# A change to a kernel

A Trainium2 kernel in Tile. Each change is traced through the code before it is run; then its result is given, and at the end why.

## The inputs

From the reference program:

~~~python
D_MODEL = 1024
BATCH = 1
SEQ = 256
DEPTH = 1
N_META = 16
DN_HEADS = 4
DN_HEAD_DIM = 128
DN_WIDTH = DN_HEADS * DN_HEAD_DIM
DN_CONV = 4
DN_CHUNK = 64
SB_HEADS = 8
SB_HEAD_DIM = 64
SB_WIDTH = SB_HEADS * SB_HEAD_DIM
SB_BLOCK = 128
N_BRANCH = 2
IN_COLS = 4 * DN_WIDTH + 2 * DN_HEADS + 3 * SB_WIDTH + N_BRANCH * D_MODEL
SPLIT_POINTS = [3 * DN_WIDTH, 4 * DN_WIDTH, 4 * DN_WIDTH + DN_HEADS, 4 * DN_WIDTH + 2 * DN_HEADS,
                4 * DN_WIDTH + 2 * DN_HEADS + 3 * SB_WIDTH]
COL_DN_V0 = 2 * DN_WIDTH
COL_SB_V0 = 4 * DN_WIDTH + 2 * DN_HEADS + 2 * SB_WIDTH
N_GROUPS = 4
EXPERTS_PER_GROUP = 8
TOP_K_IN_GROUP = 2
EXPERT_FF = 256
DEEPNORM_ALPHA = (2.0 * DEPTH) ** 0.25
DEEPNORM_BETA = (8.0 * DEPTH) ** -0.25
LN_EPS = 1e-5
RMS_EPS = 1e-6
kernel_name = "hybrid_gdn_stickbreak_hiermoe_block"
~~~

The reference program's inputs, by name, type and shape:

~~~text
x: float32 [1, 256, 1024]
meta_tokens: float32 [16, 1024]
ln_emb_g: float32 [1024]
ln_emb_b: float32 [1024]
w_in: float32 [1, 1024, 5640]
b_gate: float32 [1, 2, 1024]
dn_conv_w: float32 [1, 4, 1536]
dn_a_log: float32 [1, 4]
dn_dt_bias: float32 [1, 4]
dn_norm_g: float32 [1, 128]
w_branch_dn: float32 [1, 512, 1024]
w_branch_sb: float32 [1, 512, 1024]
w_out: float32 [1, 1024, 1024]
ln1_g: float32 [1, 1024]
ln1_b: float32 [1, 1024]
router_group_w: float32 [1, 1024, 4]
router_group_b: float32 [1, 4]
router_expert_w: float32 [1, 4, 1024, 8]
router_expert_b: float32 [1, 4, 8]
expert_w_gate: float32 [1, 4, 8, 1024, 256]
expert_w_up: float32 [1, 4, 8, 1024, 256]
expert_w_down: float32 [1, 4, 8, 256, 1024]
ln2_g: float32 [1, 1024]
ln2_b: float32 [1, 1024]
~~~

## The kernel

This version passes the check below. Parts that the changes do not touch are left out, as marked.

~~~python
# ... lines 1 to 4 stand in the diff
from concourse import mybir
from concourse._compat import with_exitstack
F32 = mybir.dt.float32
F32R = mybir.dt.float32r
BF16 = mybir.dt.bfloat16
I32 = mybir.dt.int32
U32 = mybir.dt.uint32
AF = mybir.ActivationFunctionType
# ... lines 13 to 15 left out
P = 128
D = 1024
KT = 8
NM = 16
NT = 256
L = NM + NT
HD = 4
HS = 8
NG = 4
EG = 8
NE = NG * EG
# ... lines 27 to 72 stand in the diff
NEG = -1.0e30
def f32(ap):
    return ap.bitcast(F32)
def bc(ap, shape):
    return ap.broadcast_to(shape)
def weave(fill, *chains):
    done = [0.0] * len(chains)
    live = [True] * len(chains)
    for _ in fill:
        for i, (g, n) in enumerate(chains):
            done[i] += n
            while live[i] and done[i] >= 1.0:
                done[i] -= 1.0
                live[i] = next(g, "end") != "end"
def drain(g):
    for _ in g:
        pass
@with_exitstack
def block_kernel(ctx: ExitStack, tc: tile.TileContext, io, out, dbg=None):
    nc = tc.nc
    V, A, G, T, S = nc.vector, nc.scalar, nc.gpsimd, nc.tensor, nc.sync
    ctx.enter_context(tc.manual_schedule(engines={mybir.EngineType.Pool}))
    A.preload_act_table_set("silu_and_others")
    const = ctx.enter_context(tc.tile_pool(name="const", bufs=1))
    psp_cm = tc.tile_pool(name="psp", bufs=1, space=PSUM)
    psp = psp_cm.__enter__()
    PB = {"acc": 2, "gd": 3, "sb": 3}
    def ps(tag, name):
        return psp.tile([P, 512], F32, tag=tag, bufs=PB[tag], name=name)
    def v4(t):
# ... lines 103 to 108 stand in the diff
    ht = ht_cm.__enter__()
    pools = {"hx": ctx.enter_context(tc.tile_pool(name="hx", bufs=1, side="right", reuse_waits="tile"))}
# ... lines 111 to 117 stand in the diff
    S.dma_start(xm, io["meta_tokens"])
    S.dma_start(xt[0], io["x"][:P, :])
    A.dma_start(rows[0:8, :], io["ln_emb_g"].rearrange("(r p) -> r p", p=P))
    S.dma_start(xt[1], io["x"][P:, :])
    A.dma_start(rows[8:16, :], io["ln_emb_b"].rearrange("(r p) -> r p", p=P))
    A.dma_start(rows[16:64, :], io["dn_conv_w"].rearrange("j (r p) -> (j r) p", p=P))
    A.dma_start(rows[64:80, :], io["b_gate"].rearrange("j (r p) -> (j r) p", p=P))
    A.dma_start(rows[80:81, :], io["dn_norm_g"].rearrange("(r p) -> r p", p=P))
# ... lines 126 to 135 left out
    ident = const.tile([P, P], F32, name="ident")
    G.memset(ident, 0.0)
    G.affine_select(ident, ident, pattern=[[-1, P]], compare_op=ALU.not_equal, fill=1.0, base=0, channel_multiplier=1)
    one1 = const.tile([P, 1], F32, name="one1")
    V.memset(one1, 1.0)
    half = ht.tile([P, HD], F32, name="half")
    V.memset(half, 0.5)
# ... lines 143 to 146 left out
    G.affine_select(le, le, pattern=[[1, P]], compare_op=ALU.is_ge, fill=0.0, base=0, channel_multiplier=-1)
    gt = ht.tile([P, P], F32, name="gt")
    G.memset(gt, 1.0)
    G.affine_select(gt, gt, pattern=[[-1, P]], compare_op=ALU.is_gt, fill=0.0, base=0, channel_multiplier=1)
# ... lines 151 to 154 left out
        G.affine_select(t, t, pattern=[[-b, n // b], [0, b]], compare_op=ALU.is_ge, fill=0.0, base=0, channel_multiplier=1)
        G.affine_select(t, t, pattern=[[b, n // b], [0, b]], compare_op=ALU.is_ge, fill=0.0, base=b - 1, channel_multiplier=-1)
# ... lines 157 to 185 left out
    T.transpose(ptr[:, :NROW], rows[:NROW, :], ident[:NROW, :NROW])
    cols = ht.tile([P, NROW], F32, name="cols")
    A.copy(cols, ptr[:, :NROW])
# ... lines 189 to 193 left out
    hTh = ht.tile([P, KT, L], F32R, name="hTh")
    hTl = ht.tile([P, KT, L], F32R, name="hTl")
    for k in range(KT):
        pt = ps("gd" if k % 2 else "sb", f"pt{k}")
        for xa, n, c0 in ((xt[0], P, NM), (xm, NM, 0), (xt[1], P, NM + P)):
            T.transpose(pt[:, c0:c0 + n], xa[:n, k * P:(k + 1) * P], ident[:n, :n])
        hf = x0.tile([P, L], F32, name=f"hf{k}", tag="hf", bufs=3)
        if k % 4:
            A.activation(hf, pt[:, :L], AF.Identity, bias=bcol(k), scale=gcol(k))
            V.tensor_copy(hTh[:, k, :], hf)
        else:
            V.tensor_scalar(hf, pt[:, :L], gcol(k), bcol(k), op0=ALU.mult, op1=ALU.add)
            A.copy(hTh[:, k, :], hf)
        V.tensor_sub(hTl[:, k, :], hf, f32(hTh[:, k, :]))
    x0_cm.__exit__(None, None, None)
    gs_cm = tc.tile_pool(name="gs", bufs=1, reuse_waits="tile")
    mx = gs_cm.__enter__()
    wring = []
# ... lines 212 to 220 stand in the diff
        return wh, wl
    def mm3(pt, lh, ll, rh, rl, first, last):
        T.matmul(pt, lh, rh, start=first, stop=False)
        T.matmul(pt, lh, rl, start=False, stop=False)
        T.matmul(pt, ll, rh, start=False, stop=last)
    w_in = io["w_in"].rearrange("(k p) c -> p k c", p=P)
    todo, split = [], []
    def columns(c0, n, n0, use):
        todo.extend((c0 + j * P, n0, use, j) for j in range(n // P))
    def project(n):
        for _ in range(n):
            i = project.i
            while len(split) < min(i + WB, len(todo)):
                c = todo[len(split)][0]
                split.append(load_split(w_in[:, :, c:c + P], f"in{c}", sub=V if len(split) in DVE_SUB else G))
            c, n0, use, j = todo[i]
            wh, wl = split[i]
            pt = ps("sb" if i % 2 and i < 16 else "acc", f"pj{c}")
            for k in range(KT):
                mm3(pt[:, n0:L], wh[:, k, :], wl[:, k, :], hTh[:, k, n0:], hTl[:, k, n0:], k == 0, k == KT - 1)
            use(pt, j)
            project.i += 1
            yield
# ... lines 244 to 247 left out
    idb = const.tile([P, P], BF16, name="idb")
# ... lines 249 to 255 left out
        G.affine_select(hsel, hsel, pattern=[[-16, HD]], compare_op=ALU.is_ge, fill=0.0, base=0, channel_multiplier=1)
        G.affine_select(hsel, hsel, pattern=[[16, HD]], compare_op=ALU.is_ge, fill=0.0, base=15, channel_multiplier=-1)
# ... lines 258 to 263 left out
        G.tensor_scalar(negu, gt, NEG, None, op0=ALU.mult)
# ... lines 265 to 275 left out
        G.affine_select(n2, n2, pattern=[[-1, P]], compare_op=ALU.not_equal, fill=1.0, base=0, channel_multiplier=1)
# ... lines 277 to 293 left out
    odT = [br.tile([P, HD, NT], F32R, name=f"od{n}") for n in "hl"]
# ... lines 295 to 300 left out
    osT = [br.tile([P, 4, NT], F32R, name=f"os{n}") for n in "hl"]
# ... lines 302 to 309 left out
    def sv_use(pt, j):
# ... lines 311 to 315 left out
        cs = slice(j * P, (j + 1) * P)
# ... lines 317 to 393 left out
        V.scalar_tensor_tensor(poly, poly, 1.0, zz, op0=ALU.add, op1=ALU.mult)
        V.tensor_scalar_mul(poly, poly, 2.0)
        V.scalar_tensor_tensor(poly, aa, 0.0, poly, op0=ALU.max, op1=ALU.add)
# ... lines 397 to 405 left out
    def invert(n, nh, mtf, name, box):
        bufs = 1 if n == 64 else 2
# ... lines 408 to 423 left out
        while b <= top:
# ... lines 425 to 430 left out
            py = pst(f"y{b}")
# ... lines 432 to 456 left out
    def meta(box):
# ... lines 458 to 467 left out
        sm = mx.tile([64, 1], F32, name="sm")
# ... lines 469 to 474 left out
        V.tensor_scalar(coef4, hsel, coefm, None, op0=ALU.mult)
# ... lines 476 to 558 left out
        V.tensor_scalar(rq, rq, RMS_EPS, float(P), op0=ALU.add, op1=ALU.mult)
        G.tensor_tensor(rq, rq, mhalf, op=ALU.pow)
# ... lines 561 to 613 left out
        G.tensor_tensor(sso, sso, mhalf, op=ALU.pow)
# ... lines 615 to 621 left out
        of = mx.tile([P, HD, P], F32, name=f"of{c}", tag="gtmp", bufs=2)
# ... lines 623 to 628 left out
    def both(a, b):
        live = [a, b]
# ... lines 631 to 643 left out
    def stick_breaking():
        for j in range(4):
            po = ps("sb", f"po{j}")
            for e in range(2):
# ... lines 648 to 662 left out
                two = lambda t, o: t[:, o:o + 2 * N0].rearrange("p (c n) -> p c n", c=2)[:, :, :NM]
# ... lines 664 to 686 left out
    def parameter_rows():
        for _ in range(8):
# ... lines 689 to 697 left out
        for i, nm in enumerate(("ln1_g", "ln1_b", "ln2_g", "ln2_b", "ln_emb_g", "ln_emb_b")):
            for r in (0, 32):
                S.dma_start(lnr[r + 4 * i:r + 4 * i + 4, :], io[nm].rearrange("(n c) -> n c", n=4))
        V.tensor_scalar(lnr, lnr, asc, None, op0=ALU.mult)
        A.copy(sel, self_)
        A.copy(RB[:24], lnr[:24])
        A.copy(lnh[32:], lnr[32:])
        V.tensor_sub(RB[32:], lnr[32:], f32(lnh[32:]))
    def row(pt, i, n, start, stop):
        for q in range(2):
            c = 4 * i + 2 * n + q
            T.matmul(pt[:, q * NT:(q + 1) * NT], bc(sel[:, c:c + 1], [56, P]), RB, start=start, stop=stop)
    dn = delta_net()
    sbr = stick_breaking()
    next(dn)
    weave(project(8), (mk, 1.5), (dn, 0.8))
    weave(project(8), (dn, 0.8))
    v_there.append(True)
    weave(project(4), (dn, 1.0))
    wr = glp.tile([P, 512], F32, name="wr", tag="gl", bufs=1)[:, :KT * (NG + NE)].rearrange("p (k c) -> p k c", k=KT)
    S.dma_start(wr[:, :, :NG], io["router_group_w"].rearrange("(k p) c -> p k c", p=P))
    for g in range(NG):
        S.dma_start(wr[:, :, NG + g * EG:NG + (g + 1) * EG], io["router_expert_w"][g].rearrange("(k p) e -> p k e", p=P))
    weave(project(20), (dn, 1.0), (sbr, 1.0), (parameter_rows(), 1.0))
    drain(dn)
    drain(sbr)
    gs_cm.__exit__(None, None, None)
    ht_cm.__exit__(None, None, None)
# ... lines 726 to 762 stand in the diff
    mgT = [tl.tile([P, KT, NT], F32R, name=f"mg{n}") for n in "hl"]
    stream, ahead = [], []
    for f in range(0, KT, 2):
        for nm in ("w_branch_dn", "w_branch_sb"):
            stream.append((io[nm][:, f * P:(f + 2) * P].rearrange("(k p) c -> p k c", p=P), f"{nm}{f}"))
    for n in range(2):
        for k in range(0, KT, 2):
            stream.append((io["w_out"][k * P:(k + 2) * P, n * 512:(n + 1) * 512].rearrange("(k p) c -> p k c", p=P), f"o{n}{k}"))
    def weights(i):
        while len(ahead) < min(i + WB, 13):
            src, name = stream[len(ahead)]
            ahead.append(load_split(src, name, sub=G if len(ahead) in POOL_SUB else V))
        return ahead[i]
    ln1r = tl.tile([2 * KT, P], F32, name="ln1r")
    S.dma_start(ln1r[:KT, :], io["ln1_g"].rearrange("(r p) -> r p", p=P))
    S.dma_start(ln1r[KT:, :], io["ln1_b"].rearrange("(r p) -> r p", p=P))
# ... lines 779 to 783 left out
    def router():
        S.dma_start(bias[:, :NG], io["router_group_b"].partition_broadcast(P))
        S.dma_start(bias[:, NG:], io["router_expert_b"].partition_broadcast(P))
        S.dma_start(g1, io["ln1_g"].rearrange("(p k) -> p k", k=KT))
        S.dma_start(b1, io["ln1_b"].rearrange("(p k) -> p k", k=KT))
# ... lines 789 to 796 left out
        T.matmul(pws, bc(one1, [P, P]), wrk, start=True, stop=True)
# ... lines 798 to 808 left out
    for f in range(0, KT, 2):
        ws = [(weights(f), odT), (weights(f + 1), osT)]
        for j in range(2):
            cs = slice(j * P, (j + 1) * P)
# ... lines 813 to 830 left out
    xn_cm = tc.tile_pool(name="xn", bufs=1, reuse_waits="tile")
    xn = ctx.enter_context(xn_cm)
    wo_cm = tc.tile_pool(name="wo", bufs=1, reuse_waits="tile")
    wo = wo_cm.__enter__()
    h1 = xt
    lg = keep.tile([P, 2, NG + NE], F32, name="lg")
    hv = [h1[t].rearrange("p (q k) -> p k q", k=KT) for t in range(2)]
    st1 = [keep.tile([P, 2, 6], F32, name=f"st1{i}") for i in range(2)]
    xnh, xnl = [], []
    spill = nc.dram_tensor("spill", (NT, D), F32).ap()
    def logits_half(t, n):
        pt = ps("sb", f"h1T{t}{n}")
        for k in range(4):
            T.transpose(pt[:, k * P:(k + 1) * P], h1[t][:, (4 * n + k) * P:(4 * n + k + 1) * P], ident)
        h1T = tl.tile([P, 4, P], F32, name=f"h1T{t}{n}", tag="gb", bufs=2)
        for i, cp in enumerate((V.tensor_copy, A.copy)):
            cp(h1T[:, 2 * i:2 * i + 2, :], pt[:, i * NT:(i + 1) * NT].rearrange("p (k t) -> p k t", k=2))
        plg = plgs[t]
        for k in range(4):
            T.matmul(plg, h1T[:, k, :], wr[:, 4 * n + k, :], start=n + k == 0, stop=n == 1 and k == 3)
    def scale_residual(t):
        G.tensor_tensor(h1[t], h1[t], g1s, op=ALU.mult)
    def logits(t, pool):
# ... lines 854 to 860 stand in the diff
        V.tensor_mul(nmr, nmu, r)
        V.scalar_tensor_tensor(lg[:, t], wsum, nmu, plgs[t], op0=ALU.mult, op1=ALU.add)
        V.scalar_tensor_tensor(lg[:, t], lg[:, t], r, bias, op0=ALU.mult, op1=ALU.add)
# ... lines 864 to 870 stand in the diff
    desc = keep.tile([P, EG], F32, name="desc")
    G.iota(desc, [[-1, EG]], base=EG, channel_multiplier=0, allow_small_or_imprecise_dtypes=True)
    gm, dm = (keep.tile([P, 2, 1], F32, name=f"r_{n}") for n in ("gm", "dm"))
    AA = keep.tile([P, 2, 2, NE], F32, name="AA")
    asb = keep.tile([P, 2, NE], BF16, name="asb")
    def route(t):
        def s_(name, n=NG * EG):
            return keep.tile([P, n], F32, name=f"{name}{t}", tag=f"r{name}", bufs=1)
        gl, el = lg[:, t, :NG], lg[:, t, NG:].rearrange("p (g e) -> p g e", g=NG)
        v3 = lambda x: x.rearrange("p (g e) -> p g e", g=NG)
        d3 = bc(desc[:, None, :], [P, NG, EG])
        x3 = lambda m: bc(m[:, :, None], [P, NG, EG])
        V.tensor_reduce(gm[:, t, :], gl, axis=AX.X, op=ALU.max)
        a, b, og = s_("ga", NG), s_("gb", 1), s_("go", NG)
        V.scalar_tensor_tensor(a, gl, gm[:, t, :], desc[:, :NG], op0=ALU.is_equal, op1=ALU.mult)
        V.tensor_reduce(b, a, axis=AX.X, op=ALU.max)
        V.tensor_scalar(og, a, b, None, op0=ALU.is_equal)
        x, ms = el, []
        for i in range(2):
            m, a, b, o = s_(f"m{i}", NG), s_("a"), s_("b", NG), s_("o")
            V.tensor_reduce(m, x, axis=AX.X, op=ALU.max)
            V.tensor_tensor(v3(a), x, x3(m), op=ALU.is_equal)
            V.tensor_tensor(v3(a), v3(a), d3, op=ALU.mult)
            V.tensor_reduce(b, v3(a), axis=AX.X, op=ALU.max)
            V.tensor_tensor(v3(o), v3(a), x3(b), op=ALU.is_equal)
            V.tensor_tensor(v3(AA[:, i, t, :]), v3(o), x3(og), op=ALU.mult)
            ms.append(m)
            if i == 0:
                x = v3(s_("x"))
                V.scalar_tensor_tensor(x, v3(o), NEG, el, op0=ALU.mult, op1=ALU.add)
        V.tensor_add(asb[:, t, :], AA[:, 0, t, :], AA[:, 1, t, :])
# ... lines 902 to 931 stand in the diff
                row(pt, 0, i, True, True)
                A.copy(g1s[:, i * 512:(i + 1) * 512], pt)
        steps = [(t, i) for t in range(2) for i in range(4)] if n else [(t, i) for i in range(4) for t in range(2)]
        for t, i in steps:
            wh, wl = ws[i] if n else weights(8 + i)
            ts_ = slice(t * P, (t + 1) * P)
            for k in range(2):
                kk = 2 * i + k
                mm3(pts[t], mgT[0][:, kk, ts_], mgT[1][:, kk, ts_], wh[:, k, :], wl[:, k, :], kk == 0, kk == KT - 1)
            if i == 3:
                V.scalar_tensor_tensor(h1[t][:, ns], h1[t][:, ns], ALPHA, pts[t], op0=ALU.mult, op1=ALU.add)
                V.bn_stats(st1[t][:, n, :], h1[t][:, ns])
                if n == 0:
                    logits_half(t, 0)
                elif t == 0:
                    logits(t, xn)
    wo_cm.__exit__(None, None, None)
    mo = ctx.enter_context(tc.tile_pool(name="mo", bufs=1, reuse_waits="tile"))
    rt_cm = tc.tile_pool(name="rt", bufs=1, reuse_waits="tile")
    rt = rt_cm.__enter__()
    oneb = rt.tile([P, P], BF16, name="oneb")
    G.memset(oneb, 1.0)
    offs = rt.tile([P, 1 + NE], F32, name="offs")
# ... lines 955 to 969 stand in the diff
    G.iota(smod[CAP:], [[0, 1]], base=0, channel_multiplier=1, allow_small_or_imprecise_dtypes=True)
    gl = lg[:, :, :NG]
    def warm_up(src, n, name):
        pwm = pm("g", name)
        for _ in range(n):
            T.matmul(pwm[:src.shape[1], :P], src, ident, start=True, stop=True)
    warm_up(lg.rearrange("p t c -> p (t c)"), NW1, "pwm1")
    def r2(name, n=1):
        return rt.tile([P, 2, n], F32, name=name)
    pr = pm("y", "pr")
# ... lines 980 to 984 left out
    rkc = rt.tile([P, 3, NE], F32, name="rkc")
    V.tensor_scalar_min(rkc[:, 2, :], pr[:, 2 * NE:3 * NE], float(CAP))
# ... lines 987 to 989 left out
    cnt = rt.tile([1, NE], F32, name="cnt")
    A.copy(cnt, pr[:1, 2 * NE:3 * NE])
    V.tensor_tensor_scan(offs[:, 1:], bc(one1, [P, NE]), rkc[:, 2, :], 1.0, op0=ALU.mult, op1=ALU.add)
    pos = rt.tile([P, 2, NE], F32, name="pos")
    V.tensor_add(pos, rk, bc(offs[:, None, :NE], [P, 2, NE]))
    V.scalar_tensor_tensor(pos, rk, float(CAP), pos, op0=ALU.is_lt, op1=ALU.mult)
    q2, psel = rt.tile([P, 2, 2, NE], F32, name="q2"), rt.tile([P, 2, 2], F32, name="psel")
    V.tensor_mul(q2, AA, bc(pos[:, None, :, :], [P, 2, 2, NE]))
    V.tensor_reduce(psel, q2, axis=AX.X, op=ALU.add)
    xp = ctx.enter_context(tc.tile_pool(name="xp", bufs=1, side="right", reuse_waits="tile"))
    XS = xp.tile([P, KT, NSLOT + CAP], F32, name="XS")
    XA = f32(lt.tile([P, 1024], F32R, name="XA", tag="wr2").rearrange("p (k s) -> p k s", k=KT))
    S2 = lt.tile([P, 1024], F32R, name="S2", tag="wr1").rearrange("p (t s) -> p t s", t=2)
    S1 = [S2[:, t, :] for t in range(2)]
    px = {}
    def gather(c, k, tag):
        pt = px[c, k] = pm(tag, f"px{c}{k}").rearrange("p (k s) -> p k s", k=2)
        for i in range(2):
            for t in range(2):
                s_ = S1[t][:, c * NT:(c + 1) * NT]
                T.matmul(pt[:, i, :], xnh[t][:, k + i, :], s_, start=t == 0, stop=False)
                T.matmul(pt[:, i, :], xnl[t][:, k + i, :], s_, start=False, stop=t == 1)
    def affine(dst, src, k, eng):
        if eng is A:
            A.activation(dst, src, AF.Identity, bias=b1[:, k:k + 1], scale=g1[:, k:k + 1])
        else:
            eng.tensor_scalar(dst, src, g1[:, k:k + 1], b1[:, k:k + 1], op0=ALU.mult, op1=ALU.add)
    for c in range(2):
        cs_ = slice(c * NT, (c + 1) * NT)
        for t in range(2):
            s_ = S1[t][:, cs_]
            V.tensor_scalar(s_, iot[:, cs_], psel[:, 0, t:t + 1], None, op0=ALU.is_equal)
            V.scalar_tensor_tensor(s_, iot[:, cs_], psel[:, 1, t:t + 1], f32(s_), op0=ALU.is_equal, op1=ALU.add)
        for k in range(0, KT, 2):
            gather(c, k, ("g", "g", "t", "y")[k // 2] if c else f"y{k // 4}{k // 2 % 2}")
            if c == 0:
                for i in range(2):
                    affine(XA[:, k + i, :], px[c, k][:, i, :2 * CAP], k + i, A if i else V)
# ... lines 1028 to 1046 stand in the diff
    cmax = rt.tile([1, 1], F32, name="cmax")
    V.tensor_reduce(cmax, cnt, axis=AX.X, op=ALU.max)
    cmi = mo.tile([1, 1], I32, name="cmi")
    V.tensor_copy(cmi, cmax)
    mrk = mo.tile([P, 2, NE], BF16, name="mrk")
    t0 = rt.tile([P, 2, NE], F32, name="mrk0")
    V.scalar_tensor_tensor(t0, rk, 1.0, asb, op0=ALU.add, op1=ALU.mult)
    V.tensor_scalar_add(mrk, t0, -1.0)
    rkT = mo.tile([NE, NT], BF16, name="rkT")
    ge, gp = r2("ge", NG), r2("gp")
    V.tensor_sub(ge, gl, bc(gm, [P, 2, NG]))
    A.activation(ge, ge, AF.Sigmoid, scale=-1.0)
    V.reciprocal(ge, ge)
    V.tensor_scalar_add(ge, ge, -1.0)
    V.tensor_reduce(gp, ge, axis=AX.X, op=ALU.add)
    V.reciprocal(gp, gp)
    CW = []
    for i in range(2):
        w_ = r2(f"w{i}")
        A.activation(w_, dm, AF.Sigmoid, scale=(1.0, -1.0)[i])
        V.tensor_mul(w_, w_, gp)
        c = mo.tile([P, 2, NE], F32, name=f"cw{i}")
        V.tensor_mul(c, AA[:, i], bc(w_, [P, 2, NE]))
        CW.append(c)
    A.activation(rt.tile([P, 2, 1], F32, name="warmed"), dm, AF.Silu)
    cov = mo.tile([P, 2, NE], F32, name="cov")
    V.tensor_add(cov, CW[0], CW[1])
    V.scalar_tensor_tensor(cov, rk, float(CAP), cov, op0=ALU.is_ge, op1=ALU.mult)
    rhs = glp.tile([P, 512], F32, name="rh", tag="gl", bufs=1).rearrange("p (i s) -> p i s", i=4)
    for i in range(2):
        q, a = rt.tile([P, 2, NE], F32, name=f"qr{i}"), r2(f"rs{i}")
        V.scalar_tensor_tensor(q, rk, 1.0, AA[:, i], op0=ALU.add, op1=ALU.mult)
        V.tensor_reduce(a, q, axis=AX.X, op=ALU.add)
        for t in range(2):
            V.tensor_scalar(rhs[:, 2 * i + t, :].rearrange("p (a s) -> p a s", a=2), bc(iot[:, None, :CAP], [P, 2, CAP]), a[:, t, :], None, op0=ALU.is_equal)
# ... lines 1082 to 1181 stand in the diff
    def overflow(t, hT, ow):
        S.dma_start(ow[:, :1024], spill[t * P:(t + 1) * P, :])
        for k4 in range(2):
            pt = pm("g", f"opt{t}{k4}")
            for k in range(4):
                T.transpose(pt[:, k * P:(k + 1) * P], ow[:, :1024].rearrange("p (q k) -> p k q", k=KT)[:, 4 * k4 + k, :], ident)
            for k in range(4):
                affine(hT[:, 4 * k4 + k, :], pt[:, k * P:(k + 1) * P], 4 * k4 + k, V)
        with tc.For_i(0, NE, 1) as e:
            one = bass.ds(e, 1)
            V.tensor_copy(occ, cov[:, t, one])
            og = pm("g", f"og{t}")
            for k2 in range(0, KT, 2):
                ogu = ow[:, :1024].rearrange("p (i k f) -> p i k f", k=2, i=2)
                for i, nm in enumerate(("expert_w_gate", "expert_w_up")):
# ... lines 1197 to 1203 stand in the diff
            pt = pm("t", f"ot{t}")
            for r in range(2):
                T.transpose(pt[:, r * P:(r + 1) * P], oh.rearrange("p (q r) -> p r q", r=2)[:, r, :], ident)
            oT = oo[:, FF:].rearrange("p (a b) -> p a b", a=2)
            A.copy(oT.rearrange("p a b -> p (a b)"), pt[:, :NT])
            for n in range(2):
                cs_ = slice(n * 512, (n + 1) * 512)
                odn = ow[:, 1024:].rearrange("p (r d) -> p r d", r=2)
                S.dma_start(odn, io["expert_w_down"][one].rearrange("o (p r) d -> p (o r) d", r=2)[:, :, cs_])
# ... lines 1213 to 1266 stand in the diff
        row(pt, i, n, True, True)
        A.copy((g2, b2)[i - 2][:, n * 512:(n + 1) * 512], pt)
    ms.__exit__(None, None, None)
# ... lines 1270 to 1273 left out
    mv2, nm2, rs2, nr2 = (const.tile([P, 2, w], F32, name=f"{n}2") for n, w in (("mv", 2), ("nm", 1), ("rs", 1), ("nr", 1)))
    for t in range(2):
        V.bn_aggr(mv2[:, t, :], st2[t])
    G.tensor_scalar(rs2, mv2[:, :, 1:2], LN_EPS, None, op0=ALU.add)
# ... lines 1278 to 1284 stand in the diff
    nmu, r, nmr = norm[1]
    V.tensor_mul(nmr, nmu, r)
    A.activation(o, y[t][n], AF.Identity, bias=nmr, scale=r)
# ... lines 1288 to 1290 left out
    for o, ns, t, n in (quarter(0, 0), quarter(0, 1), quarter(1, 0)):
        V.scalar_tensor_tensor(o, y[t][n], norm[t][0], g2[:, ns], op0=ALU.add, op1=ALU.mult)
        V.scalar_tensor_tensor(o, o, norm[t][1], b2[:, ns], op0=ALU.mult, op1=ALU.add)
        S.dma_start(out[t * P:(t + 1) * P, ns], o)
_SHAPES = {
    "x": (NT, D), "meta_tokens": (NM, D), "ln_emb_g": (D,), "ln_emb_b": (D,), "w_in": (D, 5640), "b_gate": (2, D),
    "dn_conv_w": (4, 1536), "dn_a_log": (HD,), "dn_dt_bias": (HD,), "dn_norm_g": (P,), "w_branch_dn": (512, D),
    "w_branch_sb": (512, D), "w_out": (D, D), "ln1_g": (D,), "ln1_b": (D,), "router_group_w": (D, NG),
    "router_group_b": (NG,), "router_expert_w": (NG, D, EG), "router_expert_b": (NE,),
    "expert_w_gate": (NE, D, FF), "expert_w_up": (NE, D, FF), "expert_w_down": (NE, FF, D), "ln2_g": (D,), "ln2_b": (D,),
}
def kernel(**inputs):
    import numpy as np
    import concourse.bacc as bacc
    from concourse.bass_utils import run_bass_kernel_spmd
    nc = bacc.Bacc("TRN2", target_bir_lowering=False, num_devices=1, dynamic_dma_scratch_size=1024)
    arrays, io = {}, {}
    for name, shape in _SHAPES.items():
        a = np.ascontiguousarray(np.asarray(inputs[name]).reshape(shape))
        arrays[name] = a
        io[name] = nc.dram_tensor(name, shape, mybir.dt.from_np(a.dtype), kind="ExternalInput").ap()
# ... lines 1312 to 1316 left out
~~~

## The check

Each version is built for the chip and then run in the instruction-level simulator with its race detector on. The run must end, and the outputs must be finite and agree with the reference within bounds. A version can fail by a data race, a semaphore race, a deadlock, NaN or inf, wrong values, a read of memory that it has not written, or a refusal by the build. The simulator fills memory that was never written with NaN and refuses most reads of bytes that still belong to an earlier tile. Tile gives a tile its slot at its first write; tiles of one tag take their slots in the order in which the code first writes them, while other ready work may be reordered; a deadlock over slots is found when the kernel is built.

## Change 1, to the kernel above

~~~diff
--- before.py
+++ after.py
@@ -1,4 +1,3 @@
-import itertools
 from contextlib import ExitStack
 import concourse.bass as bass
 import concourse.tile as tile
@@ -27,46 +26,17 @@
 FF = 256
 CAP = 64
 NSLOT = 2 * NT
-EXU = 11
-EXE = 2
-EXL = 2
-EXD = 2
-ND = 2
-HXU = 20
+GU_EX, DN_EX = 4, 3
+GU_EE, GU_MP = 2, 1
 WB = 3
 WR = 3
 DVE_SUB = (6, 8, 10)
-OVJ = 15
 NW1 = 10
 POOL_SUB = (1, 3)
 POOL_ADD = ()
 RT_AT = 2
 XR_AT = (0, 6)
 NW2 = 12
-SEQ = [(k, int(s), *(e or [""])) for k, s, *e in (w.split(":") for w in (
-    "L5:-1 sc:1 ch00:-1 ch01:-1 cl13:0:D gl0:0 cl00:-1:D ch02:-1 G13:0 cl01:-1:P gs0:0 dl10:1:D yh0:1 R2:0 gl1:0 G00:-1 L0:-3 yl0:1 ch03:-1 "
-    "xh1:-1 G01:-1 R3:-31 sA0:1 cl02:-1:D ch10:-1 D10:1 gs1:0 si:0 ch11:-1 D11:1 cl03:-1:D xl1:-1 L1:-3 G02:-1 R1:-50 L2:-3 sB0:1 ch12:-1 "
-    "cl10:-1:D dh00:0 cl11:-1:D L3:-3 sr:0 G03:-1 xh0:-2 sm:0 G10:-1 yh1:1 cl12:-1:D tu:0 dl00:0:D yl1:1 ph:0 G11:-1 G12:-1 sA1:1 sB1:1 pl:0 "
-    "D00:0 L4:-2 dh10:0 ch13:-1 xl0:-2 R0:-1 D01:0 "
-).split())]
-PLACE = {k: float(p) for k, p in (w.split(":") for w in (
-    "D10.0:1.2720 G00.0:-2.5096 G01.0:-1.6996 G02.0:-1.6796 G03.0:-1.5096 G10.0:-0.7696 G11.0:-0.7292 G12.0:-0.6292 G13.0:-0.5992 "
-    "L0.0:-8.7196 L1.0:-7.7596 R1.0:-0.7896 R2.0:-0.8396 R3.0:-0.5896 ch00.0:-5.7296 ch01.0:-6.7596 ch02.0:-4.3896 ch03.0:-5.8696 "
-    "ch10.0:-2.4696 ch11.0:-1.3896 ch12.0:-0.8296 ch13.0:-0.7296 cl00.0:-4.7696 cl01.0:-6.7496 cl02.0:-1.8696 cl03.0:-1.7296 cl10.0:-1.5092 "
-    "cl11.0:-0.8696 cl12.0:-0.7688 cl13.0:-0.5996 gl0.0:-0.7692 gs0.0:-0.6796 gs1.0:0.1404 sA0.0:1.2716 sc.0:1.2304 sm.0:0.2704 "
-    "xh0.0:-7.5196 xh1.0:-1.5296 xl0.0:-3.8696 xl1.0:-0.8996 yl0.0:1.2704 ch00.1:-0.5796 ch01.1:-0.5696 ch02.1:-0.4896 ch10.1:0.2708 "
-    "cl00.1:-0.4796 cl02.1:0.0104 cl03.1:0.2404 dl00.1:1.5304 gs1.1:1.2708 si.1:1.2904 xh0.1:-0.6296 ch12.2:1.4004 cl02.2:1.2712 "
-    "D11.13:14.3504 G01.13:12.2708 G02.13:12.2712 G03.13:12.3004 G12.13:12.5604 ch01.13:12.1104 ch03.13:12.2404 cl01.13:12.1704 "
-    "cl10.13:12.2704 cl12.13:12.5204 dh10.13:13.5204 dl10.13:13.5704 yh1.13:14.4104 D00.14:15.1212 D01.14:15.1304 D10.14:15.5204 "
-    "D11.14:16.0604 G00.14:13.1204 G01.14:13.1304 G02.14:13.1312 G03.14:13.2704 cl02.14:13.1308 cl03.14:13.2104 dh00.14:15.1204 "
-    "dh10.14:15.1704 dl00.14:15.1208 dl10.14:15.2908 gl0.14:13.3404 gs1.14:14.2104 pl.14:14.6204 sA0.14:15.4308 sA1.14:16.2712 "
-    "sB0.14:16.2404 sB1.14:16.3304 tu.14:14.4504 yh0.14:15.3004 yh1.14:16.2504 yl0.14:15.4204 yl1.14:16.2804 D00.15:16.4904 D01.15:16.5404 "
-    "D10.15:17.5208 D11.15:17.5304 G00.15:14.2412 G01.15:14.3004 G02.15:14.4204 G12.15:15.0104 G13.15:15.2904 ch02.15:14.2108 "
-    "ch03.15:14.2404 ch10.15:14.2804 ch11.15:14.3104 ch12.15:14.4604 ch13.15:15.2004 cl12.15:14.6104 cl13.15:15.2104 gl1.15:15.3304 "
-    "gs0.15:15.2804 gs1.15:15.4208 ph.15:16.2808 pl.15:16.4604 sA0.15:17.5204 sA1.15:24.2804 sB0.15:19.3304 sB1.15:32.5304 sc.15:16.5004 "
-    "si.15:15.4304 sr.15:16.2704 tu.15:16.2708 xh0.15:13.2804 xh1.15:14.2304 xl0.15:13.4704 xl1.15:14.2408 yh0.15:17.1404 yh1.15:20.2104 "
-    "yl0.15:17.3604 yl1.15:20.2108 "
-).split())}
 LN_EPS = 1e-5
 RMS_EPS = 1e-6
 ALPHA = 2.0 ** 0.25
@@ -103,6 +73,7 @@
         return t.rearrange("p (h t) -> p h t", h=HD)
     late_cm = tc.tile_pool(name="late", bufs=1)
     lt = ctx.enter_context(late_cm)
+    rg = ctx.enter_context(tc.tile_pool(name="rg", bufs=1, reuse_waits="tile"))
     br_cm = tc.tile_pool(name="br", bufs=1)
     br = br_cm.__enter__()
     ht_cm = tc.tile_pool(name="ht", bufs=1)
@@ -111,7 +82,7 @@
     glp = ctx.enter_context(tc.tile_pool(name="glp", bufs=1, side="right", reuse_waits="tile"))
     x0_cm = tc.tile_pool(name="x0", bufs=1)
     x0 = x0_cm.__enter__()
-    hx = pools["hx"].tile([P, 2048], F32, name="h1", tag="ru", bufs=1).rearrange("p (t d) -> p t d", t=2)
+    hx = pools["hx"].tile([P, 2048], F32, name="h1", tag="rd", bufs=1).rearrange("p (t d) -> p t d", t=2)
     xt = [hx[:, t, :] for t in range(2)]
     xm = x0.tile([NM, D], F32, name="xm")
     rows = x0.tile([P, P], F32, name="rows")
@@ -212,9 +183,9 @@
     def load_split(src, name, pool=None, bufs=WB, sub=None):
         a, b = src.shape[1:]
         wring.append(name)
-        raw, wh, wl = (
-            pl_.tile([P, 1024], dt, name=f"{n}_{name}", tag=t_, bufs=bf).rearrange("p (a b) -> p a b", a=a)
-            for n, t_, dt, pl_, bf in (("wr", f"wr{len(wring) % WR}", F32, lt, 1), ("wh", "wh", F32R, pool or lt, bufs), ("wl", "wl", F32R, pool or lt, bufs)))
+        raw = lt.tile([P, 1024], F32, name=f"wr_{name}", tag=f"wr{len(wring) % WR}").rearrange("p (a b) -> p a b", a=a)
+        both = (pool or rg).tile([P, 2048], F32R, name=f"ws_{name}", tag="rd", bufs=bufs)
+        wh, wl = (both[:, i * 1024:(i + 1) * 1024].rearrange("p (a b) -> p a b", a=a) for i in range(2))
         S.dma_start(raw, src)
         A.copy(wh, raw)
         (sub or V).tensor_sub(wl, raw, f32(wh))
@@ -726,37 +697,26 @@
     ex_cm = tc.tile_pool(name="ex", bufs=1, side="right", reuse_waits="tile")
     ex = ctx.enter_context(ex_cm)
     raw = {}
-    units = []
-    order = ["ex"] * EXU + ["ee"] * EXE
-    ring = order[:EXD] + ["mp"] * EXL + order[EXD:]
-    while len(order) < HXU:
-        order.append(ring[0])
-        ring = ring[1:] + ring[:1]
-    ring = ["hx"] + ring
-    pools["ex"] = ex
-    def unit(name):
-        i = len(units)
-        units.append(name)
-        k = order[i] if i < len(order) else ring[(i - len(order)) % len(ring)]
-        return pools[k].tile([P, 2048], F32, name=name, tag="ru", bufs=ring.count(k))
-    def load_all():
-        for j in range(NE // 2 + 1):
-            for e in range(2 * j, min(2 * j + 2, NE)):
-                raw[e] = [[], None]
-                for c in range(2):
-                    t = unit(f"gu{e}{c}").rearrange("p (a k f) -> p a k f", a=2, k=4)
-                    for a_, nm in enumerate(("expert_w_gate", "expert_w_up")):
-                        S.dma_start(t[:, a_], io[nm][e].rearrange("(p k) f -> p k f", k=KT)[:, 4 * c:4 * c + 4, :])
-                    raw[e][0].append(t)
-                    yield
-            for e in range(max(2 * j - 2, 0), 2 * j):
-                raw[e][1] = unit(f"dn{e}").rearrange("p (r d) -> p r d", r=2)
+    pools["ex"], pools["rg"] = ex, rg
+    gu_order = ["ex"] * GU_EX + ["ee"] * GU_EE + ["mp"] * GU_MP
+    dn_order = ["ex"] * DN_EX + ["rg"] * WB + ["hx"]
+    taken = {"gu": 0, "rd": 0}
+    def unit(tag, name):
+        order = gu_order if tag == "gu" else dn_order
+        k = order[taken[tag] % len(order)]
+        taken[tag] += 1
+        return pools[k].tile([P, 4096 if tag == "gu" else 2048], F32, name=name, tag=tag, bufs=order.count(k))
+    def load_gu(*es):
+        for e in es:
+            if e < NE:
+                raw[e] = [unit("gu", f"gu{e}").rearrange("p (a k f) -> p a k f", a=2, k=KT), None]
+                for a_, nm in enumerate(("expert_w_gate", "expert_w_up")):
+                    S.dma_start(raw[e][0][:, a_], io[nm][e].rearrange("(p k) f -> p k f", k=KT))
+    def load_dn(*es):
+        for e in es:
+            if e < NE:
+                raw[e][1] = unit("rd", f"dn{e}").rearrange("p (r d) -> p r d", r=2)
                 S.dma_start(raw[e][1], io["expert_w_down"][e].rearrange("(p r) d -> p r d", r=2))
-                yield
-    loading, loaded = load_all(), []
-    def load(n):
-        while len(loaded) < min(n, 3 * NE):
-            loaded.append(next(loading))
     keep = ctx.enter_context(tc.tile_pool(name="keep", bufs=1, side="right"))
     tl_cm = tc.tile_pool(name="tl", bufs=1, side="right", reuse_waits="tile")
     tl = tl_cm.__enter__()
@@ -854,7 +814,6 @@
         logits_half(t, 1)
         mv, r = row_stats(st1[t], P, f"l1{t}")
         if t:
-            presplit(1, V)
             scale_residual(0)
         nmu, nmr = (keep.tile([P, 1], F32, name=f"{n}{t}") for n in ("nmu", "nmr"))
         V.tensor_scalar_mul(nmu, mv[:, 0:1], -1.0)
@@ -864,7 +823,7 @@
         route(t)
         A.activation(h1[t], h1[t], AF.Identity, bias=nmr, scale=r)
         for l_, n in ((xnh, "h"), (xnl, "l")):
-            l_.append(pool.tile([P, 1024], F32R, name=f"xn{n}{t}", tag="xn", bufs=2 * ND).rearrange("p (k q) -> p k q", k=KT))
+            l_.append(pool.tile([P, 1024], F32R, name=f"xn{n}{t}", tag=f"xn{t}{n}").rearrange("p (k q) -> p k q", k=KT))
         A.dma_start(spill[t * P:(t + 1) * P, :], h1[t])
         A.copy(xnh[t], hv[t])
         G.tensor_sub(xnl[t], hv[t], f32(xnh[t]))
@@ -902,30 +861,14 @@
         V.tensor_sub(ms[0], ms[0], ms[1])
         V.tensor_mul(ms[0], ms[0], og)
         V.tensor_reduce(dm[:, t, :], ms[0], axis=AX.X, op=ALU.add)
-    ready = {}
-    def part(n, q, name):
-        return (mo if q == 3 else lt).tile([P, 1024], F32R, name=name, tag=n, bufs=1 if q == 3 else WB)
-    def split_1(e, q):
-        wh, wl = (part(n, q, f"{n}{e}{q}").rearrange("p (a k f) -> p a k f", k=2, a=2) for n in ("wh", "wl"))
-        src = raw[e][0][q // 2][:, :, 2 * (q % 2):2 * (q % 2) + 2, :]
-        A.copy(wh, src)
-        ready[e, q] = wh, wl, src
-    def split_2(e, q, sub):
-        wh, wl, src = ready[e, q]
-        sub.tensor_sub(wl, src, f32(wh))
-    ahead4 = iter(range(4))
-    def presplit(n, sub=G):
-        for q in itertools.islice(ahead4, n):
-            split_1(0, q)
-            split_2(0, q, sub)
     plgs = [ps("gd", f"plg{t}")[:, :NG + NE] for t in range(2)]
     for n in range(2):
         pts = [ps("acc", f"pw{n}_{t}") for t in range(2)]
         ns = slice(n * 512, (n + 1) * 512)
         if n:
             ws = [weights(12)] + [load_split(*stream[13 + i], wo, 3, G if 13 + i in POOL_SUB else V) for i in range(3)]
-            load(EXU)
-            presplit(2)
+            load_gu(0, 1, 2, 3)
+            load_dn(0, 1, 2)
             g1s = f32(lt.tile([P, 1024], F32R, name="g1s", tag="wr0"))
             for i in range(2):
                 pt = ps("sb", f"pg1s{i}")
@@ -955,15 +898,16 @@
     G.memset(offs[:, 0:1], 1.0)
     iot = rt.tile([P, NSLOT], F32, name="iot")
     G.iota(iot, [[1, NSLOT]], base=1, channel_multiplier=0, allow_small_or_imprecise_dtypes=True)
-    logits(1, xn if ND > 1 else rt)
+    logits(1, xn)
     tl_cm.__exit__(None, None, None)
     psp_cm.__exit__(None, None, None)
     pools["ee"] = ctx.enter_context(tc.tile_pool(name="ee", bufs=1, side="right", reuse_waits="tile"))
-    load(EXU + EXE)
+    load_dn(3)
+    load_gu(4, 5)
+    load_dn(4, 5)
     psm = ctx.enter_context(tc.tile_pool(name="psm", bufs=1, space=PSUM, reuse_waits="tile"))
     def pm(tag, name):
         return psm.tile([P, 512], F32, tag=tag, bufs=2 if tag == "g" else 1, name=name)
-    presplit(1)
     scale_residual(1)
     smod = mo.tile([P, 1], F32, name="smod")
     G.iota(smod[:CAP], [[0, 1]], base=0, channel_multiplier=1, allow_small_or_imprecise_dtypes=True)
@@ -1028,19 +972,17 @@
     offi = mo.tile([1, NE], I32, name="offi")
     V.tensor_scalar_add(offi, offs[:1, :NE], -1.0)
     xsd = {}
-    def slots_1(e):
-        h = e % 2
-        hi, lo = slice(CAP * h, CAP * h + CAP), slice(CAP * (1 - h), CAP * (1 - h) + CAP)
-        off_ = nc.values_load(offi[0:1, e:e + 1], engines=(mybir.EngineType.Activation, mybir.EngineType.DVE), min_val=0, max_val=CAP if e < 2 else NSLOT) if e else 0
-        xs = lt.tile([P, 1024], F32R, name=f"xs{e}", tag=f"wr{e % 2}").rearrange("p (k s) -> p k s", k=KT)
+    def slots(e, eng):
+        j, h = e // 2, e % 2
+        if h == 0:
+            xsd[j] = f32(lt.tile([P, 1024], F32R, name=f"xs{j}", tag=f"wr{j % 2}").rearrange("p (k s) -> p k s", k=KT))
+        et = mybir.EngineType.Activation if eng is A else mybir.EngineType.DVE
+        off_ = nc.values_load(offi[0:1, e:e + 1], engines=(et,), min_val=0, max_val=CAP if e < 2 else NSLOT) if e else 0
         win = (XA if e < 2 else XS)[:, :, bass.ds(off_, CAP)] if e else XA[:, :, :CAP]
-        A.copy(xs[:, :, hi], win)
-        xsd[e] = xs, hi, lo, win
-    def slots_2(e):
-        xs, hi, lo, win = xsd[e]
-        V.tensor_sub(xs[:, :, lo], win, f32(xs[:, :, hi]))
-    slots_1(0)
-    slots_2(0)
+        dst = xsd[j][:, :, CAP * h:CAP * h + CAP]
+        (A.copy if eng is A else V.tensor_copy)(dst, win)
+    slots(0, A)
+    slots(1, V)
     for c in (1, 0):
         for k in range(KT):
             affine(XS[:, k, c * NT:(c + 1) * NT], px[c, k - k % 2][:, k % 2, :], k, A if k % 2 else V)
@@ -1082,100 +1024,64 @@
     cs = mo.tile([P, NE // 2], F32, name="cs")
     rt_cm.__exit__(None, None, None)
     mp = pools["mp"] = ctx.enter_context(tc.tile_pool(name="mp", bufs=1, reuse_waits="tile"))
-    pads = [mp.tile([P, 2, P], d, name=f"hd{i}") for i, d in enumerate((F32R, F32R, F32))]
-    gst = mp.tile([P, 512], F32, name="gs")
-    sct = [mp.tile([P, NT], F32R, name=f"sc{i}") for i in range(2)]
-    occ = mp.tile([P, 1], F32, name="occ")
-    pgd, gld, gsd, scd, hid, pyd = {}, {}, {}, {}, {}, {}
-    def gate_up(e, q):
-        xs = xsd[e][0]
-        if q == 0:
-            pgd[e] = pm("g", f"pg{e}")
-        wh, wl, _ = ready.pop((e, q))
-        for k in range(2):
-            T.matmul(pgd[e], xs[:, 2 * q + k, :], wh[:, :, k, :], start=q + k == 0, stop=False)
-            T.matmul(pgd[e], xs[:, 2 * q + k, :], wl[:, :, k, :], start=False, stop=q == 3 and k == 1)
-    def gathered_1(e):
-        _, hi, lo, _ = xsd[e]
-        gld[e] = glp.tile([P, 512], F32, name=f"gl{e}", tag="gl", bufs=1)
-        A.copy(gld[e][hi], pgd[e][lo])
-    def gathered_2(e):
-        _, hi, lo, _ = xsd.pop(e)
-        if e % 2 == 0:
-            gsd[e // 2] = gst
-        V.tensor_add(gsd[e // 2][hi], pgd.pop(e)[hi], gld.pop(e)[hi])
-    pc = []
+    load_gu(6)
+    hd = []
+    occ = mo.tile([P, 1], F32, name="occ")
+    two = lambda t: [t[:, i * NT:(i + 1) * NT] for i in range(2)]
+    sct = two(lt.tile([P, 1024], F32R, name="sc", tag="wr2"))
+    gst = two(f32(xn.tile([P, 1024], F32R, name="gs", tag="xn1l")))
+    half = lambda h: slice(CAP * h, CAP * h + CAP)
+    pgd, pyd, ptd = {}, {}, {}
+    def gate_up(j, ks):
+        if 0 in ks:
+            pgd[j] = pm("g", f"pg{j}")
+        for k in ks:
+            for h in range(2):
+                T.matmul(pgd[j][half(h), :], xsd[j][:, k, half(h)], raw[2 * j + h][0][:, :, k, :], start=k == 0, stop=k == KT - 1)
     def weigh():
         pt = pm("y", "pcs")
         for i in range(2):
             for t in range(2):
                 T.matmul(pt[:, :NE], rhs[:, 2 * i + t, :], CW[i][:, t, :], start=t + i == 0, stop=t + i == 2)
-        pc.append(pt)
+        pc2 = pt[:, :NE].rearrange("p (j h) -> p h j", h=2)
+        V.tensor_copy(cs[:CAP], pc2[:CAP, 0, :])
+        V.tensor_copy(cs[CAP:], pc2[CAP:, 1, :])
+        both = glp.tile([P, 512], F32, name="hd", tag="gl", bufs=1).rearrange("p (i r s) -> p i r s", i=2, r=2)
+        hd.extend(both[:, i] for i in range(2))
     def ranks():
         prk = pm("t", "prk")
         for t in range(2):
             T.matmul(prk[:NE, t * P:(t + 1) * P], mrk[:, t, :], idb, start=True, stop=True)
         A.copy(rkT, prk[:NE, :NT])
-    def scatter_rows(j):
-        hid[j] = pm("t", f"pt{j}")
+    def scatter_map(j):
+        ptd[j] = pm("t", f"pt{j}")
         for h in range(2):
-            T.matmul(hid[j][CAP * h:CAP * h + CAP, NT:], bc(idb[:NE, 2 * j + h:2 * j + h + 1], [NE, CAP]), rkT, start=True, stop=True)
-    def scatter_map(j):
-        scd[j] = sct[j % 2]
-        V.tensor_scalar(scd[j], hid[j][:, NT:], smod, None, op0=ALU.is_equal)
-    def activate_1(j):
-        gs_ = gsd[j]
-        A.activation(gs_[:, :FF], gs_[:, :FF], AF.Silu)
-    def activate_2(j):
-        if j == 0:
-            pc2 = pc[0][:, :NE].rearrange("p (j h) -> p h j", h=2)
-            V.tensor_copy(cs[:CAP], pc2[:CAP, 0, :])
-            V.tensor_copy(cs[CAP:], pc2[CAP:, 1, :])
-        gs_ = gsd[j]
-        V.scalar_tensor_tensor(gs_[:, :FF], gs_[:, FF:], cs[:, j:j + 1], gs_[:, :FF], op0=ALU.mult, op1=ALU.mult)
+            T.matmul(ptd[j][half(h), NT:], bc(idb[:NE, 2 * j + h:2 * j + h + 1], [NE, CAP]), rkT, start=True, stop=True)
+        V.tensor_scalar(sct[j % 2], ptd[j][:, NT:], smod, None, op0=ALU.is_equal)
+    def activate(j):
+        pg, gs = pgd.pop(j), gst[j % 2]
+        A.activation(gs, pg[:, :FF], AF.Silu)
+        V.scalar_tensor_tensor(gs, pg[:, FF:], cs[:, j:j + 1], gs, op0=ALU.mult, op1=ALU.mult)
     def turn(j):
-        hv = gsd.pop(j)[:, :FF].rearrange("p (q r) -> p r q", r=2)
+        hv = gst[j % 2].rearrange("p (q r) -> p r q", r=2)
+        pt = ptd.pop(j)
         for r in range(2):
-            T.transpose(hid[j][:, r * P:(r + 1) * P], hv[:, r, :], ident)
-    def pad_1(j):
-        hv = hid[j][:, :NT].rearrange("p (r i s) -> p i r s", r=2, i=2)
-        A.copy(pads[0][:, :, :CAP], hv[:, 0])
-        A.copy(pads[2][:, :, CAP:], hv[:, 1])
-    def pad_2(j):
-        hv = hid[j][:, :NT].rearrange("p (r i s) -> p i r s", r=2, i=2)
-        V.tensor_sub(pads[1][:, :, :CAP], hv[:, 0], f32(pads[0][:, :, :CAP]))
-    def split_down_1(j, n):
-        wh, wl = (xn.tile([P, 1024], F32R, name=f"{m}d{j}{n}", tag="xn", bufs=2 * ND).rearrange("p (r d) -> p r d", r=2) for m in ("wh", "wl"))
-        src = raw[2 * j][1][:, :, n * 512:(n + 1) * 512]
-        A.copy(wh, src)
-        ready[j, n, "d"] = wh, wl, src
-    def split_down_2(j, n, sub):
-        wh, wl, src = ready[j, n, "d"]
-        sub.tensor_sub(wl, src, f32(wh))
-    def down(j, n, i):
-        begin = (j, n) not in pyd
-        if begin:
-            pyd[j, n] = pm("y", f"py{j}{n}")
-        py, (hh, hl, hf) = pyd[j, n], pads
-        if not i:
-            wh, wl, _ = ready.pop((j, n, "d"))
+            T.transpose(pt[:, r * P:(r + 1) * P], hv[:, r, :], ident)
+        A.copy(hd[j % 2], pt[:, :NT].rearrange("p (r s) -> p r s", r=2))
+    def down(j, n, tag):
+        py = pm(tag, f"py{j}{n}")
         for r in range(2):
-            first, last = begin and r == 0, not begin and r == 1
-            if i:
-                T.matmul(py, hf[:, r, :], raw[2 * j + 1][1][:, r, n * 512:(n + 1) * 512], start=first, stop=last)
-            else:
-                mm3(py, hh[:, r, :], hl[:, r, :], wh[:, r, :], wl[:, r, :], first, last)
-    def cut_1(j, n):
-        yy = lt.tile([P, 1024], F32R, name=f"yy{j}{n}", tag="wr2").rearrange("p (a b) -> p a b", a=2)
-        py = pyd[j, n]
-        pyd[j, n] = py, yy[:, 0, :], yy[:, 1, :]
+            for h in range(2):
+                T.matmul(py[half(h), :], hd[j % 2][:, r, half(h)], raw[2 * j + h][1][:, r, n * 512:(n + 1) * 512], start=r == 0, stop=r == 1)
+        yy = xn.tile([P, 1024], F32R, name=f"yy{j}{n}", tag=("xn0h", "xn0l", "xn1h")[(2 * j + n) % 3]).rearrange("p (a b) -> p a b", a=2)
         A.copy(yy[:, 0, :], py)
-    def cut_2(j, n):
-        py, yh, yl = pyd[j, n]
-        V.tensor_sub(yl, py, f32(yh))
-    def scatter(j, n, p_):
-        for t in range(2):
-            T.matmul(y[t][n], scd[j][:, t * P:(t + 1) * P], pyd[j, n][1 + p_], start=False, stop=p_ == 1 and j == NE // 2 - 1)
+        V.tensor_sub(yy[:, 1, :], py, f32(yy[:, 0, :]))
+        pyd[j, n] = yy
+    def scatter(j, n):
+        yy = pyd.pop((j, n))
+        for p_ in range(2):
+            for t in range(2):
+                T.matmul(y[t][n], sct[j % 2][:, t * P:(t + 1) * P], yy[:, p_, :], start=False, stop=p_ == 1 and j == NE // 2 - 1)
     def residual_add(n, t):
         T.matmul(y[t][n], ident, h1[t][:, n * 512:(n + 1) * 512], start=True, stop=False)
         row(y[t][n], 1, n, False, False)
@@ -1197,7 +1103,7 @@
                     S.dma_start(ogu[:, i], io[nm][one].rearrange("o (p k) f -> p (o k) f", k=KT)[:, k2:k2 + 2, :])
                 for k in range(2):
                     T.matmul(og, hT[:, k2 + k, :], ogu[:, :, k, :], start=k2 + k == 0, stop=k2 + k == KT - 1)
-            oo = glp.tile([P, 512], F32, name=f"oh{t}", tag="gl", bufs=1)
+            oo = f32(xn.tile([P, 1024], F32R, name=f"oh{t}", tag="xn1h"))[:, :512]
             oh = oo[:, :FF]
             A.activation(oh, og[:, :FF], AF.Silu)
             V.scalar_tensor_tensor(oh, og[:, FF:], occ, oh, op0=ALU.mult, op1=ALU.mult)
@@ -1213,54 +1119,48 @@
                 for r in range(2):
                     T.matmul(y[t][n], oT[:, r, :], odn[:, r, :], start=False, stop=False)
     G.memset(XS[:, :, NSLOT:], 0.0)
-    for q in pads:
-        G.memset(q.bitcast(F32), 0.0)
     y = [[pm(f"y{t}{n}", f"y{t}{n}") for n in range(2)] for t in range(2)]
     ms = tc.manual_schedule(engines={mybir.EngineType.PE, mybir.EngineType.Activation, mybir.EngineType.DVE})
     ms.__enter__()
     NJ = NE // 2
-    ENG = {"D": V, "P": G}
-    turns = []
-    def step(k, j, eng):
-        if k[0] == "R":
+    for t in range(2):
+        for n in range(2):
+            residual_add(n, t)
+    weigh()
+    ranks()
+    for j in range(NJ + 1):
+        if j < NJ:
+            gate_up(j, range(2))
+        if j > 1:
+            scatter(j - 2, 1)
+        if j < NJ:
+            scatter_map(j)
+            gate_up(j, range(2, 4))
+        if j > 0:
+            down(j - 1, 0, "y")
+        if j + 1 < NJ:
+            slots(2 * j + 2, A)
+            slots(2 * j + 3, V)
+        if j < NJ:
+            gate_up(j, range(4, KT))
             if j == 0:
-                residual_add(int(k[1]) // 2, int(k[1]) % 2)
-            return
-        if k[0] == "L":
-            turns.append(k)
-            load(len(turns))
-            return
-        v = [int(c) for c in k if c.isdigit()]
-        f = k.rstrip("0123456789")
-        if f in ("dh", "dl"):
-            v = v[:1]
-        if f in ("ch", "cl", "xh", "xl", "G", "gl", "gs"):
-            v[0] += 2 * j
-            if v[0] == 0 and f in ("ch", "cl", "xh", "xl"):
-                return
-        else:
-            v = [j] + v
-        if f in ("cl", "dl"):
-            v.append(ENG[eng])
-        OPS[f](*v)
-    OPS = {"ch": split_1, "cl": split_2, "xh": slots_1, "xl": slots_2, "G": gate_up, "gl": gathered_1, "gs": gathered_2, "sr": scatter_rows,
-           "sc": scatter_map, "si": activate_1, "sm": activate_2, "tu": turn, "ph": pad_1, "pl": pad_2, "dh": split_down_1, "dl": split_down_2,
-           "D": down, "yh": cut_1, "yl": cut_2, "sA": lambda j, n: scatter(j, n, 0), "sB": lambda j, n: scatter(j, n, 1)}
-    plan = sorted((PLACE.get(f"{k}.{j}", j + sh + i / 100), i, j) for i, (k, sh, _) in enumerate(SEQ) for j in range(NJ))
-    for _, i, j in plan:
-        k, _, eng = SEQ[i]
-        step(k, j, eng)
-        if k == "G03" and j == 0:
-            weigh()
-        if k == "gl1" and j == 0:
-            ranks()
-        if k == "gs1" and j == NJ - 1:
+                load_dn(6)
+            load_gu(2 * j + 7, 2 * j + 8)
+            activate(j)
+        if j > 0:
+            scatter(j - 1, 0)
+            down(j - 1, 1, "y" if j < NJ else "g")
+            load_dn(2 * j + 5, 2 * j + 6)
+        if j < NJ:
+            turn(j)
+        if j == NJ - 1:
             most = nc.values_load(cmi[0:1, 0:1], min_val=0, max_val=NT)
             with tc.If(most > CAP):
-                ow = unit("ow")
+                ow = unit("rd", "ow")
                 hT = f32(lt.tile([P, 1024], F32R, name="hT", tag="wr0").rearrange("p (k s) -> p k s", k=KT))
                 for t_ in range(2):
                     overflow(t_, hT, ow)
+    scatter(NJ - 1, 1)
     g2, b2 = (f32(lt.tile([P, 1024], F32R, name=f"{n}2s", tag=t)) for n, t in (("g", "wr0"), ("b", "wr1")))
     for i, n, tag in ((2, 0, "g"), (3, 0, "g"), (2, 1, "y"), (3, 1, "t")):
         pt = pm(tag, f"ln2{i}{n}")
@@ -1278,7 +1178,7 @@
     G.tensor_tensor(rs2, rs2, mhalf[:, :2, None], op=ALU.pow)
     V.tensor_scalar_mul(nm2, mv2[:, :, 0:1], -1.0)
     norm = [(nm2[:, t, :], rs2[:, t, :], nr2[:, t, :]) for t in range(2)]
-    hx = unit("o").rearrange("p (t d) -> p t d", t=2)
+    hx = unit("rd", "o").rearrange("p (t d) -> p t d", t=2)
     def quarter(t, n):
         return hx[:, t, :][:, n * 512:(n + 1) * 512], slice(n * 512, (n + 1) * 512), t, n
     o, ns, t, n = quarter(1, 1)
~~~

### Trace

1. Diff in order.
- Constants: `EXU`…`OVJ`, `SEQ`, `PLACE` and `itertools` go; `GU_EX, DN_EX = 4, 3` and `GU_EE, GU_MP = 2, 1` come.
- New pool `rg`; h1's tile in `hx` gets tag `rd`.
- `load_split` puts both halves in one [P,2048] tile, tag `rd`, 3 buffers.
- `unit` now serves two orders: `gu` tiles of 16 KiB, `rd` tiles of 8 KiB.
- The xn tiles get tags `xn0h`, `xn0l`, `xn1h`, `xn1l`, one buffer each.
- The presplits go; loads are placed by hand.
- `slots` fills one half of `xsd[j]` in wr0/wr1.
- gate_up and down become fp32 matmuls into PSUM halves. `sct` sits in wr2, `gst` in xn1l, `hd` in glp, `yy` in three xn tags.
- The overflow scratch `oh` moves to xn tag `xn1h`.
- The plan-driven steps become a loop over 17 trips; `ow` and `o` come from tag `rd`.

2. Are the new matmul operands legal? gate_up multiplies `xsd[j][:, k, half(h)]` (F32, K=128, 64 columns) by `raw[2 * j + h][0][:, :, k, :]` (F32, 2×256 = 512 columns) into `pgd[j][half(h), :]`. Output starts are partitions 0 and 64, and 512 fp32 fill one bank. Both halves open with start at k=0. They share a bank but not a quadrant, and the Trainium skill's PSUM page says the bits are cleared per bank × quadrants written, so neither clears the other's. down has the same form with r=0,1. Shapes agree.

3. Do the vector operands hold? `V.scalar_tensor_tensor(gs, pg[:, FF:], cs[:, j:j + 1], gs, ...)` has one PSUM input. `V.tensor_sub(yy[:, 1, :], py, f32(yy[:, 0, :]))` has one as well. Closed.

4. The `gu` ring has order length 4+2+1 = 7. gu0..3 go in ex, gu4 and gu5 in ee, gu6 in mp. Trip j loads 2j+7 and 2j+8, which reuse 2j and 2j+1; their last readers are in `gate_up(j, range(4, KT))`, two lines earlier. Trip 0 gives gu7/gu8 over gu0/gu1; trip 12 gives gu31 and stops at `e < NE`. The ring advances.

5. The `rd` ring also has order length 3+3+1 = 7. dn0..2 go in ex, dn3..5 in rg and dn6 in hx, where h1 stood. h1's last readers are the four `residual_add` calls, now before the loop, and `load_dn(6)` comes in trip 0. Trip j ≥ 1 loads 2j+5 and 2j+6 over 2j-2 and 2j-1, read by down(j-1, 0) and down(j-1, 1), both issued. Trip 13 gives dn31. `ow` is number 32, 32%7 = 4: rg, whose oldest occupant is dn25, read by down(12). `o` is number 33, index 5: rg again, over dn26 of down(13). Neither waits on a later reader.

6. `xsd`: slots(0, A) and slots(1, V) fill xsd[0] in wr0, after g1s. Trip 0 fills xsd[1] in wr1, after S2's gathers. Trip 7 fills xsd[8] in wr0; xsd[6] was last read in trip 6. In trip 15, hT takes wr0, last used by xsd[14], read in trip 14. `sct` in wr2 follows XA, whose readers are slots(0) and slots(1). No cycle.

7. Values: `hd` layout is [q, r, slot], from `gst` viewed "p (q r) -> p r q", matching the "(p r) d -> p r d" view of the down weights. The scatter map compares rank with `smod` on the same partition halves. `hd`'s glp slot follows `rhs`, whose readers are the matmuls in weigh().

8. PSUM: g×2, y, t and y00..y11 make 8 banks. pt_j lives from scatter_map(j) to the copy in turn(j); py15,1 takes `g` when pg15 is done.

9. Space: ee grows 16 KiB; mo loses the two q == 3 parts, 8 KiB; mp loses pads 3, gst 2 and sct 2 KiB. Net growth is about 1 KiB in the expert phase. During rt it is about 8 KiB; the total cannot be formed because pool contents are left out.

10. The yy ring has tag index (2j+n)%3. Trip 1: down(0,0) goes to xn0h and down(0,1) to xn0l; scatter(0,0) sits between them. Trip 2: scatter(0,1), down(1,0) in xn1h, scatter(1,0), down(1,1) in xn0h, whose holder yy00 is done. A middle trip 8: down(7,0) has index 14%3=2; the earlier xn1h holder was index 11, yy(5,1), scattered in trip 7. Each tag comes round three products later and the delay is at most two. Closed inside the loop.

11. Does `oh` find xn1h free? It is first written inside `if j == NJ - 1:`, at j = 15, in the overflow If. Trip 15 in order: gate_up(15), scatter(13,1), scatter_map(15), down(14,0), gate_up, activate(15), scatter(14,0), down(14,1), turn(15), If.
- yy(14,0) has index 28%3 = 1: xn0l, scattered.
- yy(14,1) has index 29%3 = 2: `xn1h`, written by down(14,1) in this trip.
- Its reader is scatter(14,1), reached by `if j > 1: scatter(j - 2, 1)` only in trip 16, after the If.

12. Following that: `oo = f32(xn.tile(..., name=f"oh{t}", tag="xn1h"))` has one buffer. `A.activation(oh, og[:, :FF], AF.Silu)` needs the slot that yy(14,1) holds until the two PE scatter pairs have run. Those matmuls stand behind the If on PE, and `ms = tc.manual_schedule(...)` fixes PE, Activation and DVE in written order. An If block is also scheduled as one unit, so scatter(14,1) cannot slip before or into it. oh0 waits on scatter(14,1), which waits on the end of the If containing oh0. The cycle is in the traced program whether or not any expert overflows.

13. Does another buffer offer a way out? The pool's `bufs=1` applies and the tag has no second slot. The removed line took `oh` from glp tag `gl`, so that cover is gone.

14. Weighing: the xn1h cycle is certain on every schedule and is found when slots are assigned at build. A space refusal is only possible, from the unseen total in step 9. No wrong value or race was found in the loop. The forecast is a slot deadlock at `oh0`.

Verdict before the run: it deadlocks (chance of passing: 4 in 100).

### Result

The version deadlocked.

~~~text
DeadlockException: Deadlock detected!
Tile oh0_5127 (needed by I-5075, BassTileConditionalBlock from kernel.py::1158) is waiting for a slot of tag 'xn1h' of pool 'xn' (bufs=1); all of that tag's slots are held by yy141_5055.
If the tiles on a line above must be live at the same time, raise bufs= for their tag or give some of them another tag.
  line 1213, in kernel: with tile.TileContext(nc) as tc:
~~~

## Trying a fix

Steps 11 and 12 found it: oh0_5127 is `oh0`, yy141_5055 is yy(14,1), and I-5075 is the If. A repair needs a tag whose holder is scattered before the If: `xn0h`, left by yy(13,1), qualifies, and yy(15,0) takes it only afterwards.

~~~diff
--- before.py
+++ after.py
@@ -1104,5 +1104,5 @@
                 for k in range(2):
                     T.matmul(og, hT[:, k2 + k, :], ogu[:, :, k, :], start=k2 + k == 0, stop=k2 + k == KT - 1)
-            oo = f32(xn.tile([P, 1024], F32R, name=f"oh{t}", tag="xn1h"))[:, :512]
+            oo = f32(xn.tile([P, 1024], F32R, name=f"oh{t}", tag="xn0h"))[:, :512]
             oh = oo[:, :FF]
             A.activation(oh, og[:, :FF], AF.Silu)
~~~

Index 27 % 3 = 0 puts yy(13,1) in `xn0h`, and scatter(13,1) precedes the If in trip 15. Index 30 % 3 = 0 puts yy(15,0) there after the If, so no wait runs backwards. The tile size is unchanged, so no space is added. `ow`, `hT` and the PSUM tags also find finished holders. What remains is a race or wrong value that the build failure hid. Chance of passing: 85 in 100.

The patched version passed the check.

The run confirms that moving `oh` to `xn0h` clears the deadlock that the build reported; the patched version was not run on a chip. The patch cures the fault for the check. It gives up no part of the change, and down(15, 0) already stands behind the If. Another tag is not the only possible repair, since the message also names a larger `bufs=`. By the same count the tag `xn0l` would serve too: scatter(14, 0) precedes the If. Neither of these was run. The result does not show whether the overflow branch was entered.

## Why change 1 failed

An If is placed as one unit, and here PE, Activation and DVE keep the written order, so a slot that its body needs cannot wait for a reader on those engines that is written after it. That rule comes from the message and from the way conditional blocks are scheduled; the order of the readers comes from the code. Before the change, `oh` took its slot from glp tag `gl`, outside the xn tags, where no tile waited for a reader behind the If.

On a chip. The build stops while the instructions are being ordered, so no program exists and nothing reaches a chip.

The trace in hindsight. Steps 11 and 12 decided it. One slip, in step 4: the last reader is said to be "two lines earlier", but `gate_up(j, range(4, KT))` stands three lines before `load_gu(2 * j + 7, 2 * j + 8)`; the order it claims still holds. Step 9 left the space total open because pool contents are left out; the patched version, which differs from the failing one in one tag, settles that, and with it the operand and value questions of steps 2, 3 and 7 for the simulator.

To carry over. When scratch inside a conditional block is moved onto a rotating tag, work out which tiles hold its slots at the block's place in issue order, and whether their last readers come before the block.
